# A change to a kernel

A Trainium2 kernel in Tile. Each change is traced through the code before it is run; then its result is given, and at the end why.

## The inputs

From the reference program:

~~~python
D_MODEL = 1024
BATCH = 1
SEQ = 512
DEPTH = 2
DEC_BATCH = 1
DEC_SEQ = 32
PAST_LEN = 1024
CHUNK = 64
N_A_LAYERS = DEPTH // 2
N_B_LAYERS = DEPTH - N_A_LAYERS
PLE_DIM = 256
D_FF = 2816
NORM_EPS = 1e-6
SSM_EXPAND = 2
D_INNER = SSM_EXPAND * D_MODEL
SSM_HEAD_DIM = 64
SSM_HEADS = D_INNER // SSM_HEAD_DIM
SSM_GROUPS = 4
SSM_HEADS_PER_GROUP = SSM_HEADS // SSM_GROUPS
D_STATE = 128
CONV_W = 4
CONV_DIM = D_INNER + 2 * SSM_GROUPS * D_STATE
IN_DIM = D_INNER + CONV_DIM + SSM_HEADS
SSD_CHUNK = CHUNK
SB_HEAD_DIM = 64
SB_HEADS = D_MODEL // SB_HEAD_DIM
SB_KV_HEADS = 4
SB_Q_PER_KV = SB_HEADS // SB_KV_HEADS
Q_BLOCK = 128
kernel_name = "yoco_mamba2_stickbreak_stream_step"
~~~

The reference program's inputs, by name, type and shape:

~~~text
x_prompt: float32 [1, 512, 1024]
x_sample: float32 [1, 32, 1024]
p_prompt: float32 [2, 1, 512, 256]
p_sample: float32 [2, 1, 32, 256]
state_ssm: float32 [1, 1, 32, 64, 128]
state_conv: float32 [1, 1, 3, 3072]
cache_k: float32 [1, 1024, 4, 64]
cache_v: float32 [1, 1024, 4, 64]
ffn_norm: float32 [2, 2, 1024]
ffn_w_gate: float32 [2, 2, 1024, 2816]
ffn_w_up: float32 [2, 2, 1024, 2816]
ffn_w_down: float32 [2, 2, 2816, 1024]
mix_norm: float32 [2, 1024]
ssm_w_in: float32 [1, 1024, 5152]
ssm_conv_w: float32 [1, 4, 3072]
ssm_conv_b: float32 [1, 3072]
ssm_dt_bias: float32 [1, 32]
ssm_a_log: float32 [1, 32]
ssm_d: float32 [1, 32]
ssm_norm: float32 [1, 2048]
ssm_w_out: float32 [1, 2048, 1024]
kv_norm: float32 [1024]
w_k: float32 [1024, 256]
w_v: float32 [1024, 256]
sb_w_q: float32 [1, 1024, 1024]
sb_w_o: float32 [1, 1024, 1024]
ple_norm: float32 [2, 1024]
ple_w_gate: float32 [2, 1024, 1024]
ple_w_proj: float32 [2, 256, 1024]
final_norm: float32 [1024]
~~~

## The kernel

This version passes the check below. Parts that the changes do not touch are left out, as marked.

~~~python
import concourse.bass as bass
import concourse.tile as tile
from concourse import mybir
F32 = mybir.dt.float32
F32R = mybir.dt.float32r
BF16 = mybir.dt.bfloat16
AF = mybir.ActivationFunctionType
ALU = mybir.AluOpType
P = 128
D = 1024
KC = D // P
TP = 512
TS = 32
T = TP + TS
H = T // 2
FF = 2816
NF = FF // P
GROUPS = ((0, 8), (8, 16), (16, 22))
NG = 4
NCH = 4
W = 547
SOFF = 515
# ... lines 23 to 33 stand in the diff
        pool = ctx.enter_context(tc.tile_pool(name="pool", bufs=1))
        def halves(ap):
            return ap.rearrange("p (a b) -> p a b", a=2)
        xg = {}
        def open_xg():
            xg["st"] = ExitStack()
            xg["pool"] = xg["st"].enter_context(tc.tile_pool(name="xg", bufs=1, side="right", reuse_waits="tile"))
        open_xg()
        ctx.callback(lambda: xg["st"].close())
        gains = const.tile([P, 10, KC], F32, name="gains")
        nc.sync.dma_start(gains, io["gains"])
        x = [pool.tile([P, T], F32, tag=f"x{c}", name=f"x{c}") for c in range(KC)]
        vecs = const.tile([P, 24 * 4 + 24 + 16 + 16 + 2], F32, name="vecs")
        nc.scalar.dma_start(vecs, io["vecs"])
# ... lines 48 to 54 left out
        nc.scalar.dma_start(hist, io["hist"])
        ones = const.tile([P, P], F32, name="ones")
        V.memset(ones, 1.0)
        epsb = const.tile([P, 1], F32, name="epsb")
        V.memset(epsb, EPS)
        ident = const.tile([P, P], F32, name="ident")
        G.affine_select(out=ident, in_=ones, compare_op=ALU.is_equal, fill=0.0, base=0, pattern=[[-1, P]], channel_multiplier=1)
        upper = const.tile([P, P], F32, name="upper")
        G.affine_select(out=upper, in_=ones, compare_op=ALU.is_ge, fill=0.0, base=0, pattern=[[1, P]], channel_multiplier=-1)
        identb = const.tile([P, P], BF16, name="identb")
        V.tensor_copy(identb, ident)
        def fetch_w(ap, n):
            raw = pool.tile([P, 1024], F32, tag="wraw", name="wraw", bufs=2)
            nc.sync.dma_start(raw[:, :n], ap)
            return raw
        def load_w(ap, n, eng=None, raw=None):
            if raw is None:
                raw = fetch_w(ap, n)
            hi = pool.tile([P, 1024], F32R, tag="whi", name="whi", bufs=2)
            S.activation(hi[:, :n], raw[:, :n], AF.Copy)
# ... lines 75 to 80 stand in the diff
            for k, (xh, xl) in enumerate(xs):
                wh = hi[:, off + k * P:off + (k + 1) * P]
                wl = lo[:, off + k * P:off + (k + 1) * P]
# ... lines 84 to 90 stand in the diff
            V.tensor_tensor(out=dst_lo, in0=src, in1=dst_hi.bitcast(F32), op=ALU.subtract)
        early = []
        for c in range(KC):
            if c in (0, 2):
                early.append(fetch_w(io["wgu"][0, 0, c // 2], 1024))
            nc.sync.dma_start(x[c], io["x"][:, c, :])
        class Norm:
            def __init__(self, name, ring=None, share=None):
                self.g = NORMS[name]
                self.name = name
                self.ring = ring
                self.share = share
                self.parts = [None] * KC
                self.acc = None
            def chunk(self, c):
                if self.ring is None:
                    h = xg["pool"].tile([P, T], F32R, tag=f"xh{c}", name=f"xh{c}")
                    l = xg["pool"].tile([P, T], F32R, tag=f"xl{c}", name=f"xl{c}")
                else:
                    h, l = self.ring()
                if self.share is None:
                    tag = "sq" if self.acc is not None else "acc"
                    sq = pool.tile([P, T], F32, tag=tag, name=tag, bufs=2 if tag == "sq" else 1)
                    S.activation(sq, x[c], AF.Square)
                    if self.acc is None:
                        self.acc = sq
                    else:
                        G.tensor_tensor(out=self.acc, in0=self.acc, in1=sq, op=ALU.add)
                gp = gains[:, self.g, c:c + 1]
                S.activation(h, x[c], AF.Identity, scale=gp)
                V.scalar_tensor_tensor(out=l, in0=x[c], scalar=gp, in1=h.bitcast(F32), op0=ALU.mult, op1=ALU.subtract)
                self.parts[c] = (h, l)
            def scale(self, psum):
                if self.share is not None:
                    self.r = self.share.r
                else:
                    self.r = rsqrt_of(psum, [self.acc], D)
                return self.r
        def rsqrt_of(psum, accs, n, tag="r"):
# ... lines 130 to 140 stand in the diff
            V.scalar_tensor_tensor(out=r, in0=m, scalar=1.5, in1=y, op0=ALU.add, op1=ALU.mult)
            return r
        def ffn(i, norm, after, psum, tmp, ring):
            r = None
            for lo_f, hi_f in GROUPS:
                hs = []
                for f in range(lo_f, hi_f):
                    wg = load_w(io["wgu"][i, f, 0], 1024, raw=early.pop(0) if early else None)
                    wu = load_w(io["wgu"][i, f, 1], 1024, raw=early.pop(0) if early else None)
                    pg = psum()
                    product(pg, wg, norm.parts)
                    if r is None:
                        r = norm.scale(psum)
                    pu = psum()
                    product(pu, wu, norm.parts)
                    rv = halves(r[:, :])
                    t = tmp.tile([P, T], F32, tag="ft", name="ft", bufs=2)
                    V.tensor_tensor(out=halves(t[:, :]), in0=pg[:, :, :H], in1=rv, op=ALU.mult)
                    S.activation(t, t, AF.Silu)
                    u = tmp.tile([P, T], F32, tag="fu", name="fu", bufs=2)
                    V.tensor_tensor(out=halves(u[:, :]), in0=pu[:, :, :H], in1=rv, op=ALU.mult)
                    G.tensor_tensor(out=u, in0=u, in1=t, op=ALU.mult)
                    h, l = ring()
                    split(h, l, u)
                    hs.append((h, l))
# ... lines 166 to 181 left out
        def ple(i, norm, after, psum, tmp):
            ps_in = ple_inputs(i, tmp)
            prj = tmp.tile([P, KC, T], F32, tag="plp", name="plp")
            for m in range(KC):
                if m % 4 == 0:
                    wp = load_w(io["wple"][i, m // 4], 1024)
                pp = psum()
# ... lines 189 to 203 left out
        def mamba(norm, after):
            with tc.tile_pool(name="mt", bufs=1, reuse_waits="tile") as tmp, \
                    tc.tile_pool(name="mp", bufs=2, space=bass.MemoryType.PSUM, reuse_waits="tile") as pm, \
                    tc.tile_pool(name="ma", bufs=4, space=bass.MemoryType.PSUM, reuse_waits="tile") as pa, \
                    tc.tile_pool(name="md", bufs=1, space=bass.MemoryType.DRAM) as pd:
                def psum():
                    return pm.tile([P, 2, 512], F32, tag="mm", name="mm")
# ... lines 211 to 301 left out
                def ssd(g, o):
                    y = tmp.tile([P, 4, T], F32, tag="y", name="y", bufs=1)
                    state = None
                    for c, (off, n) in enumerate(chunks):
# ... lines 306 to 333 left out
                            state = tmp.tile([P, 8, 64], F32, tag="st", name="st", bufs=3)
# ... lines 335 to 356 left out
                        new = tmp.tile([P, 8, 64], F32, tag="st", name="st", bufs=3)
# ... lines 358 to 369 left out
                def gnorm(g, y, z):
                    accs = []
                    for t in range(4):
# ... lines 373 to 378 left out
                        else:
                            accs = [sq]
                    rg = rsqrt_of(psum, accs, 512, tag="rg")
                    parts = []
# ... lines 383 to 390 left out
                def out_proj(g, parts):
                    for m in range(KC):
                        if m % 2 == 0:
                            wgt = load_w(io["wout"][g, m // 2], 1024)
# ... lines 395 to 401 left out
                for g in range(NG):
# ... lines 403 to 405 left out
                    if waiting is not None:
# ... lines 407 to 410 left out
        def keys(norm, psum, tmp, kvp):
            kT, vT, vtok, kk, kl = [], [], [], [], []
            r = None
            for a in range(2):
                for which, lst in ((0, kT), (1, vT)):
                    wgt = load_w(io["wkv"][which, a], 1024)
# ... lines 417 to 421 left out
                    V.tensor_tensor(out=halves(t[:, :]), in0=ps[:, :, :H], in1=halves(r[:, :]), op=ALU.mult)
                    nc.scalar.dma_start(io["kv_out"][which, a], t)
                    lst.append(t)
            for a in range(2):
                both = []
                low = kvp.tile([P, TP], F32R, name=f"kl{a}")
                for b in range(2):
                    own, other = slice(64 * b, 64 * b + 64), slice(64 - 64 * b, 128 - 64 * b)
                    t = kvp.tile([P, TP], F32R, name=f"kk{a}{b}")
                    S.activation(t[own, :], kT[a][own, :TP], AF.Copy)
                    V.tensor_tensor(out=low[own, :], in0=kT[a][own, :TP], in1=t[own, :].bitcast(F32), op=ALU.subtract)
                    S.activation(t[other, :], kT[a][own, :TP], AF.Copy)
                    both.append(t)
                kk.append(both)
                kl.append(low)
            for blk in range(5):
                n = P if blk < 4 else TS
                ps = psum()
                for a in range(2):
                    TE.transpose(ps[:n, 0, a * P:(a + 1) * P], vT[a][:, blk * P:blk * P + n], ident)
                t = kvp.tile([P, 256], F32, name=f"vt{blk}")
                V.tensor_copy(t[:n, :], ps[:n, 0, :256])
                vtok.append(t)
            return kT, kk, kl, vtok
        def attention(norm, after, kT, kk, kl, vtok):
# ... lines 447 to 480 stand in the diff
                    tri = tmp.tile([P, P], F32, name="tri")
                    G.affine_select(out=tri, in_=ones, compare_op=ALU.is_ge, fill=0.0, base=0, pattern=[[-1, P]], channel_multiplier=1)
                    V.tensor_scalar(ntri, tri, -1.0, None, op0=ALU.mult)
                    V.tensor_scalar(nones, ones, -1.0, None, op0=ALU.mult)
# ... lines 485 to 621 stand in the diff
            pp = st.enter_context(tc.tile_pool(name="fp", bufs=4, space=bass.MemoryType.PSUM, reuse_waits="tile"))
            def psum():
                return pp.tile([P, 2, 512], F32, tag="mm", name="mm")
            def ring():
                return (tmp.tile([P, T], F32R, tag="hh", name="hh", bufs=12),
                        tmp.tile([P, T], F32R, tag="hl", name="hl", bufs=12))
            return st, psum, tmp, ring
        n00 = Norm("f00")
        for c in range(KC):
            n00.chunk(c)
        st, psum, tmp, ring = phase()
        nm0 = Norm("m0")
        ffn(0, n00, nm0.chunk, psum, tmp, ring)
        st.close()
        n01 = Norm("f01")
        mamba(nm0, n01.chunk)
        kvp = ctx.enter_context(tc.tile_pool(name="kvp", bufs=1, reuse_waits="tile"))
        st, psum, tmp, ring = phase()
        np0 = Norm("p0", ring=ring)
        ffn(1, n01, np0.chunk, psum, tmp, ring)
        nkv = Norm("kv")
        ple(0, np0, nkv.chunk, psum, tmp)
        kvs = keys(nkv, psum, tmp, kvp)
        n10 = Norm("f10", share=nkv)
        for c in range(KC):
# ... lines 647 to 652 left out
        st, psum, tmp, ring = phase()
# ... lines 654 to 656 left out
        def last(c):
# ... lines 658 to 663 left out
                V.tensor_tensor(out=fin["acc"], in0=fin["acc"], in1=sq, op=ALU.add)
# ... lines 665 to 671 left out
def kernel(**inputs):
# ... lines 673 to 679 left out
    def rows(v):
# ... lines 681 to 707 left out
    wq = g["sb_w_q"][0].reshape(D, 2, 2, 4, 64).transpose(0, 1, 3, 2, 4).reshape(D, D)
    a["wq"] = units(wq)
    wo = g["sb_w_o"][0].reshape(2, 2, 4, 64, D).transpose(0, 2, 1, 3, 4).reshape(D, D)
# ... lines 711 to 717 left out
    arrays, io = {}, {}
    for name, v in a.items():
        v = np.ascontiguousarray(v)
        arrays["in_" + name] = v
        io[name] = nc.dram_tensor("in_" + name, v.shape, mybir.dt.from_np(v.dtype), kind="ExternalInput").ap()
    for name, shape in outs.items():
        io[name] = nc.dram_tensor("out_" + name, shape, F32, kind="ExternalOutput").ap()
# ... lines 725 to 731 left out
    kv = r["out_kv_out"].transpose(0, 3, 1, 2).reshape(2, T, 4, 64)
# ... lines 733 to 735 left out
~~~

## The check

Each version is built for the chip and then run in the instruction-level simulator with its race detector on. The run must end, and the outputs must be finite and agree with the reference within bounds. A version can fail by a data race, a semaphore race, a deadlock, NaN or inf, wrong values, a read of memory that it has not written, or a refusal by the build. The simulator fills memory that was never written with NaN and refuses most reads of bytes that still belong to an earlier tile. Tile gives a tile its slot at its first write; tiles of one tag take their slots in the order in which the code first writes them, while other ready work may be reordered; a deadlock over slots is found when the kernel is built.

## Change 1, to the kernel above

~~~diff
--- before.py
+++ after.py
@@ -23,11 +23,90 @@
 PAST = 1024
 EPS = 1e-6
 BIG = -1.0e30
-SP = 5
+NZ, NF1, NSP, NZT, NAT, NRUN = 6, 1, 8, 4, 4, 4
+ORDERED = "TVSG"
 NORMS = {"f00": 0, "f01": 1, "f10": 2, "f11": 3, "m0": 4, "m1": 5, "kv": 6, "p0": 7, "p1": 8, "fin": 9}
+class Plan:
+    LAG = 0.2
+    def __init__(self, slots):
+        self.busy = dict.fromkeys("TVSG", 0.0)
+        self.slots = {k: [0.0] * n for k, n in slots.items()}
+        self.events, self.chains = {}, []
+    def add(self, rank, chain):
+        c = {"rank": rank, "gen": chain, "t": 0.0, "on": None, "at": 0.0}
+        self.step(c)
+    def step(self, c):
+        for req in c["gen"]:
+            kind = req[0]
+            if kind == "put":
+                self.slots[req[1]].append(c["t"])
+            elif kind == "set":
+                self.events[req[1]] = c["t"]
+            elif kind == "sleep":
+                c["t"] += req[1]
+            elif kind == "spawn":
+                n = {"rank": c["rank"], "gen": req[1], "t": c["t"], "on": c["on"]}
+                self.step(n)
+            else:
+                c["req"] = req
+                if c not in self.chains:
+                    self.chains.append(c)
+                    self.chains.sort(key=lambda v: v["rank"])
+                return
+        if c in self.chains:
+            self.chains.remove(c)
+    def start(self, c):
+        kind, t = c["req"][0], c["t"]
+        if kind == "get":
+            free = self.slots[c["req"][1]]
+            return max(t, min(free)) if free else None
+        if kind == "wait":
+            when = [self.events.get(e) for e in c["req"][1:]]
+            return None if None in when else max([t] + when)
+        return max(t + (self.LAG if kind != c["on"] else 0.0), self.busy[kind])
+    def run(self):
+        while self.chains:
+            best = None
+            for c in self.chains:
+                t = self.start(c)
+                if t is not None and (best is None or t < best[0] - 1e-9):
+                    best = t, c
+            assert best is not None, [(c["rank"], c["req"][:2]) for c in self.chains]
+            t, c = best
+            kind = c["req"][0]
+            if kind == "get":
+                free = self.slots[c["req"][1]]
+                free.remove(min(free))
+                c["t"] = t
+            elif kind == "wait":
+                if t > c["t"]:
+                    c["on"] = None
+                c["t"] = t
+            else:
+                c["req"][2]()
+                c["t"] = self.busy[kind] = t + c["req"][1]
+                c["on"] = kind
+            self.step(c)
+def t_ns(n):
+    return n / 2400.0
+def s_ns(n, psum=False):
+    return n / 1200.0 + (0.052 if psum else 0.094)
+def v_ns(n):
+    return n / 960.0 + 0.069
 def _body(tc, io):
     nc = tc.nc
-    V, S, G, TE = nc.vector, nc.scalar, nc.gpsimd, nc.tensor
+    ordered = set()
+    class Engine:
+        def __init__(self, name, engine):
+            self.name, self.engine = name, engine
+        def __getattr__(self, op):
+            def emit(*args, **kw):
+                ins = getattr(self.engine, op)(*args, **kw)
+                if self.name in ordered:
+                    tc.keep_in_program_order(ins)
+                return ins
+            return emit
+    V, S, G, TE = (Engine(n, e) for n, e in (("V", nc.vector), ("S", nc.scalar), ("G", nc.gpsimd), ("T", nc.tensor)))
     from contextlib import ExitStack
     with ExitStack() as ctx:
         const = ctx.enter_context(tc.tile_pool(name="const", bufs=1))
@@ -75,6 +154,8 @@
             lo = pool.tile([P, 1024], F32R, tag="wlo", name="wlo", bufs=2)
             (eng or V).tensor_tensor(out=lo[:, :n], in0=raw[:, :n], in1=hi[:, :n].bitcast(F32), op=ALU.subtract)
             return hi, lo
+        def sides(ps):
+            return [p[:, :H] for p in ps] if isinstance(ps, list) else [ps[:, 0, :H], ps[:, 1, :H]]
         def product(ps, wgt, xs, first=True, last=True, off=0):
             hi, lo = wgt
             n = len(xs)
@@ -84,7 +165,7 @@
                 steps = ((wh, xh), (wh, xl), (wl, xh))
                 for j, (w, v) in enumerate(steps):
                     for a in range(2):
-                        TE.matmul(ps[:, a, :H], w, v[:, a * H:(a + 1) * H],
+                        TE.matmul(sides(ps)[a], w, v[:, a * H:(a + 1) * H],
                                   start=first and k == 0 and j == 0, stop=last and k == n - 1 and j == 2)
         def split(dst_hi, dst_lo, src):
             S.activation(dst_hi, src, AF.Copy)
@@ -130,11 +211,14 @@
             ps = psum()
             for i, acc in enumerate(accs):
                 for a in range(2):
-                    TE.matmul(ps[:, a, :H], ones, acc[:, a * H:(a + 1) * H], start=i == 0, stop=i == len(accs) - 1)
+                    TE.matmul(sides(ps)[a], ones, acc[:, a * H:(a + 1) * H], start=i == 0, stop=i == len(accs) - 1)
             y = pool.tile([P, T], F32, tag="sq", name="ry", bufs=2)
-            S.activation(halves(y[:, :]), ps[:, :, :H], AF.Abs_reciprocal_sqrt, bias=epsb, scale=1.0 / n)
             m = pool.tile([P, T], F32, tag="sq", name="rm", bufs=2)
-            V.tensor_scalar(halves(m[:, :]), ps[:, :, :H], -0.5 / n, -0.5 * EPS, op0=ALU.mult, op1=ALU.add)
+            pairs = [(slice(i * H, (i + 1) * H), p) for i, p in enumerate(sides(ps))] if isinstance(ps, list) else [(slice(0, T), None)]
+            for cols, p in pairs:
+                src, dst = (ps[:, :, :H], halves) if p is None else (p, lambda v: v)
+                S.activation(dst(y[:, cols]), src, AF.Abs_reciprocal_sqrt, bias=epsb, scale=1.0 / n)
+                V.tensor_scalar(dst(m[:, cols]), src, -0.5 / n, -0.5 * EPS, op0=ALU.mult, op1=ALU.add)
             V.tensor_tensor(out=m, in0=m, in1=y, op=ALU.mult)
             V.tensor_tensor(out=m, in0=m, in1=y, op=ALU.mult)
             r = pool.tile([P, T], F32, tag=tag, name=tag)
@@ -447,34 +531,28 @@
             with ExitStack() as keep, \
                     tc.tile_pool(name="ap", bufs=1, space=bass.MemoryType.PSUM, reuse_waits="tile") as pp:
                 qp = keep.enter_context(tc.tile_pool(name="aq", bufs=1, reuse_waits="tile"))
-                def psum(tag="mm"):
-                    return pp.tile([P, 2, 512], F32, tag=tag, name=tag, bufs=2 if tag == "z" else 1)
                 qT = [qp.tile([P, 4, T], F32, name=f"qT{a}") for a in range(2)]
-                def queries(a):
-                    for c in range(4 * a, 4 * a + 4):
-                        wgt = load_w(io["wq"][c], 1024)
-                        ps = psum("z" if c in (1, 2) else "mm")
-                        product(ps, wgt, norm.parts)
-                        if c == 0:
-                            norm.scale(lambda: psum("z"))
-                        V.scalar_tensor_tensor(out=halves(qT[a][:, c % 4, :]), in0=ps[:, :, :H], scalar=0.125,
-                                               in1=halves(norm.r[:, :]), op0=ALU.mult, op1=ALU.mult)
-                def mix(a, tmp, tags):
-                    parts = []
-                    for e in range(4):
-                        h = tmp.tile([P, T], F32R, name=f"oh{a}{e}")
-                        l = tmp.tile([P, T], F32R, name=f"ol{a}{e}")
-                        for i in range(2):
-                            cols = slice(i * H, (i + 1) * H)
-                            split(h[:, cols], l[:, cols], qT[a][:, e, cols])
-                        parts.append((h, l))
-                    for m in range(KC):
-                        wgt = load_w(io["wo"][m, :, 512 * a:512 * a + 512], 512)
-                        ps = psum(tags[m % len(tags)])
-                        product(ps, wgt, parts)
-                        V.tensor_tensor(out=halves(x[m][:, :]), in0=ps[:, :, :H], in1=halves(x[m][:, :]), op=ALU.add)
-                        if a == 1:
-                            after(m)
+                def bank(tag, bufs=1):
+                    return pp.tile([P, 512], F32, tag=tag, name=tag, bufs=bufs)
+                def two():
+                    return [bank("z", NZ), bank("z", NZ)]
+                def half_product(ps, wgt, parts, i, k0, k1):
+                    hi, lo = wgt
+                    for k in range(k0, k1):
+                        xh, xl = parts[k]
+                        wh, wl = hi[:, k * P:(k + 1) * P], lo[:, k * P:(k + 1) * P]
+                        for j, (w, v) in enumerate(((wh, xh), (wh, xl), (wl, xh))):
+                            TE.matmul(ps[:, :H], w, v[:, i * H:(i + 1) * H], start=k == 0 and j == 0,
+                                      stop=k == len(parts) - 1 and j == 2)
+                def query(a, e, i, ps):
+                    cols = slice(i * H, (i + 1) * H)
+                    V.scalar_tensor_tensor(out=qT[a][:, e, cols], in0=ps[:, :H], scalar=0.125, in1=norm.r[:, cols],
+                                           op0=ALU.mult, op1=ALU.mult)
+                def mixed(m, i, ps):
+                    cols = slice(i * H, (i + 1) * H)
+                    V.tensor_tensor(out=x[m][:, cols], in0=ps[:, :H], in1=x[m][:, cols], op=ALU.add)
+                def outputs(tmp, a):
+                    return [(tmp.tile([P, T], F32R, name=f"oh{a}{e}"), tmp.tile([P, T], F32R, name=f"ol{a}{e}")) for e in range(4)]
                 with tc.tile_pool(name="at", bufs=1, reuse_waits="tile") as tmp:
                     ntri = tmp.tile([P, P], F32R, name="ntri")
                     nones = tmp.tile([P, P], F32R, name="nones")
@@ -485,137 +563,308 @@
                     mask = tmp.tile([P, 4, P], BF16, name="mask")
                     G.memset(mask, 0.0)
                     G.affine_select(out=mask, in_=mask, compare_op=ALU.is_gt, fill=BIG, base=0, pattern=[[0, 4], [1, P]], channel_multiplier=-1)
-                    masks = tmp.tile([TS, 8, TS], BF16, name="masks")
+                    masks = tmp.tile([TS, 16, TS], BF16, name="masks")
                     G.memset(masks, 0.0)
-                    G.affine_select(out=masks, in_=masks, compare_op=ALU.is_gt, fill=BIG, base=0, pattern=[[0, 8], [1, TS]], channel_multiplier=-1)
+                    G.affine_select(out=masks, in_=masks, compare_op=ALU.is_gt, fill=BIG, base=0, pattern=[[0, 16], [1, TS]], channel_multiplier=-1)
                     mask = mask[:, :, :].rearrange("p a b -> p (a b)")
                     masks = masks[:, :, :].rearrange("p a b -> p (a b)")
-                    def query_parts(a):
-                        qq = []
+                    ax = {}
+                    qq = {}
+                    def own(b):
+                        return slice(64 * b, 64 * b + 64), slice(64 - 64 * b, 128 - 64 * b)
+                    def query_tiles(a, tp):
                         for b in range(2):
-                            own, other = slice(64 * b, 64 * b + 64), slice(64 - 64 * b, 128 - 64 * b)
-                            t = tmp.tile([P, 4, TP], F32R, tag=f"qq{b}", name=f"qq{b}")
-                            for e in range(4):
-                                S.activation(t[own, e, :], qT[a][own, e, :TP], AF.Copy)
-                                V.tensor_tensor(out=t[other, e, :], in0=qT[a][own, e, :TP], in1=t[own, e, :].bitcast(F32), op=ALU.subtract)
-                            qq.append(t)
-                        return qq
+                            qq[a, b] = tp.tile([P, 4, TP], F32R, name=f"qq{a}{b}")
+                    def query_high(a, b, e):
+                        mine, _ = own(b)
+                        S.activation(qq[a, b][mine, e, :], qT[a][mine, e, :TP], AF.Copy)
+                    def query_low(a, b, e):
+                        mine, other = own(b)
+                        V.tensor_tensor(out=qq[a, b][other, e, :], in0=qT[a][mine, e, :TP], in1=qq[a, b][mine, e, :].bitcast(F32),
+                                        op=ALU.subtract)
+                    def add(out, lhsT, rhs, start=False, stop=False):
+                        TE.matmul(out, lhsT, rhs, start=start, stop=stop, skip_group_check=True)
                     turn = [0]
                     def softplus(t, z):
                         turn[0] += 1
                         if turn[0] % 2:
-                            S.activation(t, z, AF.Abs)
-                            S.activation(t, t, AF.Exp, scale=-1.0)
-                            S.activation(t, t, AF.Ln, bias=1.0)
-                            V.scalar_tensor_tensor(out=t, in0=z, scalar=0.0, in1=t, op0=ALU.max, op1=ALU.add)
+                            yield "S", s_ns(512, True), lambda: S.activation(t, z, AF.Abs)
+                            yield "S", s_ns(512), lambda: S.activation(t, t, AF.Exp, scale=-1.0)
+                            yield "S", s_ns(512), lambda: S.activation(t, t, AF.Ln, bias=1.0)
+                            yield "V", v_ns(512), lambda: V.scalar_tensor_tensor(out=t, in0=z, scalar=0.0, in1=t, op0=ALU.max, op1=ALU.add)
                         else:
-                            V.tensor_scalar(t, z, 40.0, None, op0=ALU.min)
-                            S.activation(t, t, AF.Exp)
-                            S.activation(t, t, AF.Ln, bias=1.0)
-                            V.tensor_tensor(out=t, in0=z, in1=t, op=ALU.max)
-                    def parts_tile(width):
-                        return (tmp.tile([P, 2, width], F32R, tag="sh", name="sh", bufs=SP),
-                                tmp.tile([P, 2, width], F32R, tag="sl", name="sl", bufs=SP))
-                    def halve(sh, sl, t):
-                        G.tensor_scalar(sh, t, 1.0, 0.0, op0=ALU.mult, op1=ALU.add)
-                        V.tensor_tensor(out=sl, in0=t, in1=sh.bitcast(F32), op=ALU.subtract)
-                    def add(out, lhsT, rhs, start=False, stop=False):
-                        TE.matmul(out, lhsT, rhs, start=start, stop=stop, skip_group_check=True)
-                    def cum(out, n, b, later, sh, sl):
-                        for n2, h2, l2 in later:
-                            add(out, nones[:n2, :n], h2[:n2, b, :])
-                            add(out, nones[:n2, :n], l2[:n2, b, :])
-                        add(out, ntri[:n, :n], sh[:n, b, :])
-                        add(out, ntri[:n, :n], sl[:n, b, :], stop=True)
-                    def prompt(a, qb, qq):
-                        later = []
-                        po = pp.tile([P, 512], F32, tag="o", name="o", bufs=2)
-                        cols = slice(qb * P, (qb + 1) * P)
-                        for kb in range(qb, -1, -1):
-                            keys = slice(kb * P, (kb + 1) * P)
-                            ps = psum("z")
-                            sh, sl = parts_tile(512)
-                            at = tmp.tile([P, 2, 512], F32, tag="at", name="at", bufs=2)
+                            yield "V", v_ns(512), lambda: V.tensor_scalar(t, z, 40.0, None, op0=ALU.min)
+                            yield "S", s_ns(512), lambda: S.activation(t, t, AF.Exp)
+                            yield "S", s_ns(512), lambda: S.activation(t, t, AF.Ln, bias=1.0)
+                            yield "V", v_ns(512), lambda: V.tensor_tensor(out=t, in0=z, in1=t, op=ALU.max)
+                    def halve(t, sh, sl):
+                        yield "G", 0.588, lambda: G.tensor_scalar(sh, t, 1.0, 0.0, op0=ALU.mult, op1=ALU.add)
+                        yield "V", v_ns(512), lambda: V.tensor_tensor(out=sl, in0=t, in1=sh.bitcast(F32), op=ALU.subtract)
+                    def parts_tile():
+                        return (tmp.tile([P, 512], F32R, tag="sh", name="sh", bufs=NSP),
+                                tmp.tile([P, 512], F32R, tag="sl", name="sl", bufs=NSP))
+                    class Stream:
+                        def __init__(self, name, last, halves):
+                            self.name, self.last, self.halves = name, last, halves
+                            self.run, self.sums, self.at, self.out = {}, {}, {}, None
+                        def block(self, kb, b):
+                            last = self.last
+                            yield "wait", *self.needs(kb)
+                            yield "get", "s"
+                            yield "get", "z"
+                            ps = bank("z", NZ)
+                            n, cost, logits = self.logits(kb, b, ps)
+                            yield "T", cost, logits
+                            keep_run = kb == last and last > 1
+                            if keep_run:
+                                yield "get", "run"
+                                t = self.run[b] = tmp.tile([P, 512], F32, tag="run", name="run", bufs=NRUN)
+                                if n < P:
+                                    yield "G", 0.5, lambda: G.memset(t, 0.0)
+                            else:
+                                yield "get", "zt"
+                                t = tmp.tile([P, 512], F32, tag="zt", name="zt", bufs=NZT)
+                            yield from softplus(t[:n], ps[:n])
+                            sh, sl = parts_tile()
+                            yield from halve(t, sh, sl)
+                            if kb == last:
+                                self.sums[kb, b] = sh, sl
+                                yield "set", (self.name, kb, b)
+                                if not keep_run:
+                                    yield "put", "zt"
+                            elif kb > 0:
+                                yield "spawn", self.passed(kb, b, t)
+                            else:
+                                yield "put", "zt"
+                            if kb < last:
+                                yield "wait", (self.name, kb + 1, b)
+                                later = self.sums[kb + 1, b]
+                                def ahead():
+                                    add(ps, nones, later[0])
+                                    add(ps, nones, later[1])
+                                yield "T", 2 * t_ns(512), ahead
+                            def within():
+                                add(ps[:n], ntri[:n, :n], sh[:n])
+                                add(ps[:n], ntri[:n, :n], sl[:n], stop=True)
+                            yield "T", 2 * t_ns(512), within
+                            if kb < last or last == 0:
+                                yield "put", "s"
+                            if kb < last:
+                                yield "put", "s"
+                            number = self.first + last - kb
+                            if number >= NAT // 2:
+                                yield "wait", ("mixed", number - NAT // 2)
+                            at = self.at[kb, b] = tmp.tile([P, 512], F32, tag="at", name="at", bufs=NAT)
+                            yield "S", s_ns(512, True), lambda: S.activation(at[:n], ps[:n], AF.Exp)
+                            yield "put", "z"
+                            yield "set", (self.name, "at", kb, b)
+                        def passed(self, kb, b, t):
+                            yield "wait", (self.name, kb + 1, b)
+                            run = self.run[b]
+                            yield "get", "s"
+                            yield "G", 1.225, lambda: G.tensor_tensor(out=run, in0=run, in1=t, op=ALU.add)
+                            yield "put", "zt"
+                            sh, sl = parts_tile()
+                            yield from halve(run, sh, sl)
+                            self.sums[kb, b] = sh, sl
+                            yield "set", (self.name, kb, b)
+                            if kb == 1:
+                                yield "put", "run"
+                        def mix(self, kb):
+                            yield "wait", *[(self.name, "at", kb, b) for b in range(self.halves)]
+                            number = self.first + self.last - kb
+                            if number:
+                                yield "wait", ("mixed", number - 1)
+                            if kb == self.last:
+                                yield "get", "o"
+                                self.out = bank("o")
+                            yield self.values(kb)
+                            yield "set", ("mixed", number)
+                            if kb == 0:
+                                yield self.result()
+                                yield "put", "o"
+                                yield "set", ("o", self.name)
+                    class Prompt(Stream):
+                        def __init__(self, a, qb):
+                            super().__init__((a, qb), qb, 2)
+                            self.a, self.cols = a, slice(qb * P, (qb + 1) * P)
+                        def needs(self, kb):
+                            return [("q", self.a)]
+                        def logits(self, kb, b, ps):
+                            a, keys, rows = self.a, slice(kb * P, (kb + 1) * P), slice(64 * b, 64 * b + 64)
+                            def emit():
+                                zq = ps.rearrange("p (e q) -> p e q", e=4)
+                                add(zq, kk[a][b][:, keys], qq[a, b][:, :, self.cols], start=True)
+                                add(zq, kl[a][rows, keys], qq[a, b][rows, :, self.cols])
+                                if kb == self.last:
+                                    add(ps, identb, mask)
+                            return P, (3 if kb == self.last else 2) * t_ns(512), emit
+                        def values(self, kb):
+                            def emit():
+                                for b in range(2):
+                                    kv = 2 * self.a + b
+                                    add(self.out[64 * b:64 * b + 64, :], vtok[kb][:, kv * 64:kv * 64 + 64], self.at[kb, b],
+                                        start=kb == self.last, stop=kb == 0)
+                            return "T", 4 * t_ns(512), emit
+                        def result(self):
+                            return "V", v_ns(512), lambda: V.tensor_copy(qT[self.a][:, :, self.cols],
+                                                                         self.out.rearrange("p (e q) -> p e q", e=4))
+                    class Sample(Stream):
+                        def __init__(self):
+                            super().__init__("s", PAST // P, 1)
+                            self.cache = {}
+                        def needs(self, kb):
+                            return [("q", 1)] + ([("cache", kb)] if kb < self.last else [])
+                        def load(self):
+                            yield "wait", "ax"
+                            for kb in range(self.last - 1, -1, -1):
+                                yield "get", "cache"
+                                kc = ax["pool"].tile([P, 2, P], F32, tag="kc", name="kc", bufs=3)
+                                nc.sync.dma_start(kc, io["kc"][:, :, kb * P:(kb + 1) * P])
+                                vc = ax["pool"].tile([P, 256], F32, tag="vc", name="vc", bufs=3)
+                                nc.sync.dma_start(vc, io["vc"][:, kb, :])
+                                self.cache[kb] = kc, vc
+                                yield "spawn", self.loaded(kb)
+                        def loaded(self, kb):
+                            yield "sleep", 4.0
+                            yield "set", ("cache", kb)
+                        def logits(self, kb, b, ps):
+                            new = kb == self.last
+                            n = TS if new else P
+                            def emit():
+                                for a in range(2):
+                                    for b in range(2):
+                                        rows = slice(64 * b, 64 * b + 64)
+                                        key = kT[a][rows, TP:T] if new else self.cache[kb][0][rows, a, :]
+                                        at = 256 * b + 128 * a
+                                        add(ps[:n, at:at + P].rearrange("p (e q) -> p e q", e=4), key, qT[a][rows, :, TP:T], start=a + b == 0)
+                                if new:
+                                    add(ps[:n], identb[:n, :n], masks)
+                            return n, (5 if new else 4) * t_ns(512), emit
+                        def values(self, kb):
+                            new = kb == self.last
+                            n = TS if new else P
+                            def emit():
+                                for a in range(2):
+                                    for b in range(2):
+                                        kv, at = 2 * a + b, 256 * b + 128 * a
+                                        vv = vtok[4][:TS, kv * 64:kv * 64 + 64] if new else self.cache[kb][1][:, kv * 64:kv * 64 + 64]
+                                        add(self.out[64 * b:64 * b + 64, a * P:(a + 1) * P], vv, self.at[kb, 0][:n, at:at + P],
+                                            start=new and a == 0, stop=kb == 0)
+                            return "T", 2 * t_ns(512), emit
+                        def result(self):
+                            def emit():
+                                for a in range(2):
+                                    V.tensor_copy(qT[a][:, :, TP:T], self.out[:, a * P:(a + 1) * P].rearrange("p (e q) -> p e q", e=4))
+                            return "V", 2 * v_ns(128), emit
+                        def mix(self, kb):
+                            yield from super().mix(kb)
+                            if kb < self.last:
+                                yield "put", "cache"
+                    def weights(name, aps, n):
+                        for k, ap in enumerate(aps):
+                            yield "get", "w"
+                            hi = pool.tile([P, 1024], F32R, tag="whi", name="whi", bufs=2)
+                            lo = pool.tile([P, 1024], F32R, tag="wlo", name="wlo", bufs=2)
+                            raw = fetch_w(ap, n)
+                            yield "sleep", 4.0
+                            yield "S", s_ns(n), lambda: S.activation(hi[:, :n], raw[:, :n], AF.Copy)
+                            yield "V", v_ns(n), lambda: V.tensor_tensor(out=lo[:, :n], in0=raw[:, :n], in1=hi[:, :n].bitcast(F32), op=ALU.subtract)
+                            loaded[name, k] = hi, lo
+                            yield "set", (name, k)
+                    loaded = {}
+                    def dense(name, count, parts, done):
+                        for k in range(count):
+                            yield "wait", (name, k)
+                            for i in range(2):
+                                yield "get", "f"
+                                ps = bank("f", NF1)
+                                for c in range(len(parts)):
+                                    yield "T", 3 * t_ns(H) + 0.01, lambda: half_product(ps, loaded[name, k], parts, i, c, c + 1)
+                                yield "spawn", leave(done, k, i, ps)
+                            yield "put", "w"
+                    def leave(done, k, i, ps):
+                        yield "V", v_ns(H), lambda: done(k, i, ps)
+                        yield "put", "f"
+                        yield "set", (done.__name__, k, i)
+                    def later_queries():
+                        def q1(k, i, ps):
+                            query(1, k, i, ps)
+                        yield from dense("wq", 4, norm.parts, q1)
+                        xg["st"].close()
+                        ax["pool"] = keep2.enter_context(tc.tile_pool(name="ax", bufs=1, reuse_waits="tile"))
+                        query_tiles(1, ax["pool"])
+                        yield "set", "ax"
+                    def later_query_parts():
+                        for e in range(4):
+                            yield "wait", "ax", ("q1", e, 0), ("q1", e, 1)
                             for b in range(2):
-                                rows = slice(64 * b, 64 * b + 64)
-                                z = ps[:, b, :]
-                                zq = z.rearrange("p (e q) -> p e q", e=4)
-                                add(zq, kk[a][b][:, keys], qq[b][:, :, cols], start=True)
-                                add(zq, kl[a][rows, keys], qq[b][rows, :, cols])
-                                if kb == qb:
-                                    add(z, identb, mask)
-                                t = tmp.tile([P, 512], F32, tag="zt", name="zt", bufs=3)
-                                softplus(t, z)
-                                halve(sh[:, b, :], sl[:, b, :], t)
-                            for b in range(2):
-                                cum(ps[:, b, :], P, b, later, sh, sl)
-                                S.activation(at[:, b, :], ps[:, b, :], AF.Exp)
-                            later.append((P, sh, sl))
-                            for b in range(2):
-                                kv = 2 * a + b
-                                add(po[64 * b:64 * b + 64, :], vtok[kb][:, kv * 64:kv * 64 + 64], at[:, b, :],
-                                    start=kb == qb, stop=kb == 0)
-                        V.tensor_copy(qT[a][:, :, cols], po[:, :].rearrange("p (e q) -> p e q", e=4))
-                    def sample(ax):
-                        later = []
-                        po = pp.tile([P, 512], F32, tag="o", name="o", bufs=2)
-                        run = ax.tile([P, 2, 256], F32, name="run")
-                        G.memset(run, 0.0)
-                        for kb in range(PAST // P, -1, -1):
-                            new = kb == PAST // P
-                            n = TS if new else P
-                            if not new:
-                                kc = ax.tile([P, 2, P], F32, tag="kc", name="kc", bufs=3)
-                                nc.scalar.dma_start(kc, io["kc"][:, :, kb * P:(kb + 1) * P])
-                                vc = ax.tile([P, 256], F32, tag="vc", name="vc", bufs=3)
-                                nc.scalar.dma_start(vc, io["vc"][:, kb, :])
-                            ps = psum("z")
-                            for a in range(2):
-                                for b in range(2):
-                                    rows = slice(64 * b, 64 * b + 64)
-                                    key = kT[a][rows, TP:T] if new else kc[rows, a, :]
-                                    add(ps[:n, b, a * P:(a + 1) * P].rearrange("p (e q) -> p e q", e=4), key, qT[a][rows, :, TP:T], start=a == 0)
-                            if new:
-                                for b in range(2):
-                                    add(ps[:n, b, :256], identb[:n, :n], masks)
-                            z = ps[:n, :, :256]
-                            t = tmp.tile([P, 2, 256], F32, tag="zt", name="zt", bufs=3)
-                            softplus(t[:n], z)
-                            sh, sl = parts_tile(256)
-                            halve(sh[:n], sl[:n], t[:n])
-                            for b in range(2):
-                                cum(ps[:n, b, :256], n, b, later, sh, sl)
-                            at = tmp.tile([P, 2, 256], F32, tag="at", name="at", bufs=2)
-                            S.activation(at[:n], z, AF.Exp)
-                            if kb > 0:
-                                G.tensor_tensor(out=run[:n], in0=run[:n], in1=t[:n], op=ALU.add)
-                                rh, rl = parts_tile(256)
-                                halve(rh, rl, run)
-                                later = [(P, rh, rl)]
-                            for a in range(2):
-                                for b in range(2):
-                                    kv = 2 * a + b
-                                    vv = vtok[4][:TS, kv * 64:kv * 64 + 64] if new else vc[:, kv * 64:kv * 64 + 64]
-                                    add(po[64 * b:64 * b + 64, a * P:(a + 1) * P], vv, at[:n, b, a * P:(a + 1) * P],
-                                        start=new and a == 0, stop=kb == 0)
-                        for a in range(2):
-                            V.tensor_copy(qT[a][:, :, TP:T], po[:, a * P:(a + 1) * P].rearrange("p (e q) -> p e q", e=4))
-                    queries(0)
+                                yield "S", s_ns(512), lambda: query_high(1, b, e)
+                                yield "V", v_ns(512), lambda: query_low(1, b, e)
+                        yield "set", ("q", 1)
+                    def first_mix():
+                        yield "wait", ("o", "s"), *[("o", (0, qb)) for qb in range(4)]
+                        parts = outputs(ax["pool"], 0)
+                        for e, (h, l) in enumerate(parts):
+                            for i in range(2):
+                                cols = slice(i * H, (i + 1) * H)
+                                src = qT[0][:, e, cols]
+                                yield "S", s_ns(H), lambda: S.activation(h[:, cols], src, AF.Copy)
+                                yield "V", v_ns(H), lambda: V.tensor_tensor(out=l[:, cols], in0=src, in1=h[:, cols].bitcast(F32), op=ALU.subtract)
+                        def m0(k, i, ps):
+                            mixed(k, i, ps)
+                        yield from dense("wo", KC, parts, m0)
+                    for e in range(4):
+                        wgt = load_w(io["wq"][e], 1024)
+                        ps = two()
+                        product(ps, wgt, norm.parts)
+                        if e == 0:
+                            norm.scale(two)
+                        for i in range(2):
+                            query(0, e, i, ps[i])
                     tc.keep_in_program_order(S.preload_act_table_set("natural_log_exp_and_others"))
-                    qq = query_parts(0)
-                    for qb in (3, 0, 2, 1):
-                        prompt(0, qb, qq)
-                    queries(1)
-                    xg["st"].close()
-                    with tc.tile_pool(name="ax", bufs=1, reuse_waits="tile") as ax:
-                        sample(ax)
-                        qq = query_parts(1)
-                        for qb in (3, 0, 2, 1):
-                            prompt(1, qb, qq)
-                        mix(0, ax, ("mm",))
+                    query_tiles(0, tmp)
+                    for e in range(4):
+                        for b in range(2):
+                            query_high(0, b, e)
+                            query_low(0, b, e)
+                    ordered.update(ORDERED)
+                    with ExitStack() as keep2:
+                        plan = Plan({"z": NZ, "f": NF1, "o": 1, "s": NSP, "zt": NZT, "run": NRUN, "cache": 3, "w": 2})
+                        plan.events["q", 0] = 0.0
+                        sample = Sample()
+                        streams = [Prompt(0, 3), Prompt(0, 0), Prompt(0, 2), Prompt(0, 1), sample,
+                                   Prompt(1, 3), Prompt(1, 0), Prompt(1, 2), Prompt(1, 1)]
+                        number = 0
+                        for st in streams:
+                            st.first = number
+                            for kb in range(st.last, -1, -1):
+                                plan.add(number + 0.5, st.mix(kb))
+                                for b in range(st.halves):
+                                    plan.add(number + 0.1 * b, st.block(kb, b))
+                                number += 1
+                        plan.add(40, sample.load())
+                        plan.add(50, weights("wq", [io["wq"][c] for c in range(4, KC)], 1024))
+                        plan.add(60, later_query_parts())
+                        plan.add(70, later_queries())
+                        plan.add(80, weights("wo", [io["wo"][m, :, :512] for m in range(KC)], 512))
+                        plan.add(90, first_mix())
+                        plan.run()
+                    ordered.clear()
                 open_xg()
                 op = keep.enter_context(tc.tile_pool(name="ao", bufs=1, reuse_waits="tile"))
-                mix(1, op, ("mm", "z", "z"))
+                parts = outputs(op, 1)
+                for i in range(2):
+                    cols = slice(i * H, (i + 1) * H)
+                    for e, (h, l) in enumerate(parts):
+                        split(h[:, cols], l[:, cols], qT[1][:, e, cols])
+                for m in range(KC):
+                    wgt = load_w(io["wo"][m, :, 512:], 512)
+                    ps = two()
+                    product(ps, wgt, parts)
+                    for i in range(2):
+                        mixed(m, i, ps[i])
+                    after(m)
         def phase():
             st = ExitStack()
             tmp = st.enter_context(tc.tile_pool(name="ff", bufs=1, reuse_waits="tile"))
~~~

### Trace

1. The hunks, in order.
- Constants and `Plan`: `SP` becomes `NZ, NF1, NSP, NZT, NAT, NRUN = 6, 1, 8, 4, 4, 4`. A build-time list scheduler appears, with tokens for slots.
- `Engine`: wraps V, S, G, TE and pins instructions to program order while `ordered` is filled.
- `sides`, `product`, `rsqrt_of`: accept a list of two one-bank tiles.
- Attention PSUM: tag `z` 6 banks, `f` 1, `o` 1, each `[P, 512]` F32.
- Masks: `masks` grows to `[TS, 16, TS]`.
- `Stream.block`, `passed`, `mix`: tags `sh`, `sl`, `zt`, `run`, `at`.
- `Prompt` and `Sample`: logits and values. The sample logits now fill one bank instead of two half banks.
- `weights`, `dense`, `leave`: tags `wraw`, `whi`, `wlo`, `f`.
- Later queries: `xg` closes, `ax` opens and holds `kc`, `vc`, `qq10`, `qq11`, `oh`, `ol`.
- Tail: second output product through `two()`.

2. PSUM space. A `[P, 512]` F32 tile is 2048 bytes, one bank. 6 + 1 + 1 = 8 banks, all that exist. `two()` takes two of six in the first queries, and `norm.scale(two)` two more. The space closes exactly.

3. `rsqrt_of` with a list: the columns are 0:272 and 272:544, `y` and `m` are each filled by both pairs before `V.tensor_tensor(out=m, ...)`. All 544 columns are written.

4. Do the deferred lambdas read stale loop variables? `run` calls `c["req"][2]()` before `self.step(c)` resumes the generator, so `c`, `k`, `ps`, `b` and `e` still hold the values at the yield. `leave(done, k, i, ps)` binds its arguments at the call. Closed.

5. `zt` and `run`. For Prompt(0,3), kb=3: `keep_run` is true and `t` is a `run` tile. For kb=2, `passed` waits for (name, 3, b), adds `t` into `run`, puts `zt`, then splits `run` into new `sh`, `sl`. At kb=1 it puts `run` after the last split. At kb=0 `zt` is put after `halve`. For qb=0 and qb=1 the first block puts `zt` after `halve`. Each put follows the last access.

6. `s` tokens. Prompt(0,3) kb=3 takes one per half and does not put it. kb=2 takes one, reads `sums[3, b]` in `ahead`, and puts two. `passed(2)` takes one, released by kb=1. kb=0 puts its own and that of `sums[1, b]`. The count balances. First trip: eight tokens go to kb=3, 2, 1, 0, and six `z` to kb=3, 2, 1. kb=2 needs only the sums of kb=3, so it frees four tokens, and `passed(2)` is already asking at its lower rank. No cycle appears here.

7. `at`. Four tiles. Number 2 waits for `("mixed", 0)`, number 3 for `("mixed", 1)`, so at most two numbers of two tiles live. `mix` runs in number order, which also covers the single `o` bank.

8. Weights: "wq" takes one `w`, "wo" takes the second at time 0 and keeps it until the last phase. Can wq 1 to 3 still load? Each of the first three `put`s by `dense("wq")` meets both requests at equal time, and rank 50 beats rank 80, so wq proceeds through one slot. For Tile this needs the freed slot to be reused while the other stays held, which is how slots from a free pool work. Closed.

9. Sample, new block: n = 32. `G.memset(t, 0.0)` fills 128 rows before softplus writes `t[:32]`, so `halve(t, ...)` and the later full-height `nones` matmuls read written rows. Softplus reads all 512 columns of `ps[:32]`; the four products cover columns 0, 128, 256, 384, each 128 wide. The mask has 16 × 32 = 512 columns. Closed.

10. Written bits for those products: `start=a + b == 0` only on the first. It clears the bank in the quadrants written, and the other three find clear bits at disjoint columns and overwrite. The Trainium skill's PSUM page gives this as a working idiom. The values are right if the writes do not meet.

11. Do the writes meet? The lines are
`rows = slice(64 * b, 64 * b + 64)`
`at = 256 * b + 128 * a`
`add(ps[:n, at:at + P]..., key, qT[a][rows, :, TP:T], start=a + b == 0)`.
The order is (a=0,b=0) partitions 0:64, columns 0:128; (0,1) partitions 64:128, columns 256:384; (1,0) partitions 0:64, columns 128:256; (1,1) partitions 64:128, columns 384:512. Contraction is 64 rows each, so b=0 uses row tile 0 and b=1 row tile 64. All four write the same 2 KiB bank and the same output quadrants (all four at n=128, quadrant 0 at n=32).
The removed code wrote `ps[:n, b, a * P:(a + 1) * P]`, with `b` choosing the bank, so row tile 0 and row tile 64 never shared one.

12. What orders neighbour matmuls? Both are on TensorE. The tensor-engine page of the Trainium skill says matmuls in different row groups overlap, starting about 4 ns apart, although they finish in order. The PSUM page says different row tiles may not access one PSUM bank at the same time, that software must separate them, and that two such writes of one tiling mode into one bank and quadrant raise the collision at 4 or more columns. Here there are 128 columns. `keep_in_program_order` gives queue order only, and Tile adds no more between two neighbouring TensorE instructions that write one tile. Nothing lies between (0,0) and (0,1). This is a PSUM bank conflict in each of the nine sample blocks.

13. Do the prompts share it? In `Prompt.logits`, one bank sees `kk[a][b][:, keys]` over 128 rows, then `kl[a][rows, keys]` over one 64-row tile, then full height again. Two separate row tiles never meet in the bank of one block. `Sample.values` splits the output by partitions 64b with one row range, thus column tiles, which the page allows.

14. SBUF space at the `ax` phase. `at`: 3584 small + 16384 `qq` + 8192 `zt` + 8192 `run` + 32768 `sh`/`sl` + 8192 = 77312. `ax`: 6144 + 16384 + 17408 = 39936. `x` 17408, `pool` tags 35456, `qT` 17408, `kk`/`kl`/`vtok` 17408, `kT` 4352, printed constants about 2760. Sum 212040, against about 212,800. `vT` would add 4352 if it lives in `kvp`, but its allocation (lines 417 to 421) and `hist` are left out. A refusal for space is possible and cannot be decided.

15. `ps.rearrange` and `self.out.rearrange` act on a tile rather than a slice, where older lines write `po[:, :].rearrange`. Whether a tile has that method is not shown. It stays a small build risk.

16. Weighing. The token accounting, closures, written rows and written bits hold. Two build risks rest on unseen facts. The fault that the printed lines establish is in `Sample.logits`: adjacent matmuls from row tiles 0 and 64 into one `z` bank with nothing between them, where the earlier layout gave each its own bank. The forecast is a PSUM bank conflict reported as a race, at the first sample block.

Verdict before the run: it fails with a data race (chance of passing: 30 in 100).

### Result

The version failed with a data race.

~~~text
PsumBankConflict: PSUM bank conflict (core 0): PE WRITE(z_19099) and the earlier PE WRITE(z_19099) both use PSUM bank 4, partitions 0-31, and nothing orders them: the earlier instruction is PE instruction #13910 and engine PE is only synchronized with PE instructions through #13885. PSUM collision: two Tensor Engine matmuls from different row tiles (stationary operands at SBUF partitions 0 and 64, tiling mode 64x32) write the same PSUM bank quadrant (partitions 0-31 and 0-31) without ordering. The PE array runs different row tiles of one tiling mode concurrently; on trn2 this is NRT error 1004 (PSUM_COLLISION) at 4 or more fp32 columns per matmul and silently wrong sums at 1-2 columns.
Prior Instruction I-19105 :  PE Matmult out=[dt.float32@z_19099_set:[[512, 32], [1, 128]]] in=[dt.float32@qT0_18125_set+512:[[2176, 64], [544, 4], [1, 32]], dt.float32@kv00_13922_set+512:[[544, 64], [1, 32]]] start_tensor_calc=True stop_tensor_calc=False tile_size=(64, 32) tile_position=(0, 0) 
Current Instruction I-19106 :  PE Matmult out=[dt.float32@z_19099_set+256:[[512, 32], [1, 128]]] in=[dt.float32@qT0_18125_set+139776:[[2176, 64], [544, 4], [1, 32]], dt.float32@kv00_13922_set+35328:[[544, 64], [1, 32]]] start_tensor_calc=False stop_tensor_calc=False tile_size=(64, 32) tile_position=(64, 0) 
~~~

## Trying a fix

Steps 11 and 12 found it: I-19105 and I-19106 are the (a=0, b=0) and (0, 1) products of `Sample.logits`, at positions (0, 0) and (64, 0), both in `z_19099`, bank 4. Each `b` needs its own bank again; a gate keeps six enough.

~~~diff
--- before.py
+++ after.py
@@ -601,8 +601,9 @@
                         yield "G", 0.588, lambda: G.tensor_scalar(sh, t, 1.0, 0.0, op0=ALU.mult, op1=ALU.add)
                         yield "V", v_ns(512), lambda: V.tensor_tensor(out=sl, in0=t, in1=sh.bitcast(F32), op=ALU.subtract)
-                    def parts_tile():
-                        return (tmp.tile([P, 512], F32R, tag="sh", name="sh", bufs=NSP),
-                                tmp.tile([P, 512], F32R, tag="sl", name="sl", bufs=NSP))
+                    def parts_tile(width):
+                        return (tmp.tile([P, width], F32R, tag="sh", name="sh", bufs=NSP),
+                                tmp.tile([P, width], F32R, tag="sl", name="sl", bufs=NSP))
                     class Stream:
+                        width = 512
                         def __init__(self, name, last, halves):
                             self.name, self.last, self.halves = name, last, halves
@@ -610,8 +611,9 @@
                         def block(self, kb, b):
                             last = self.last
-                            yield "wait", *self.needs(kb)
+                            gate = self.first + last - kb - NZ // 2
+                            yield "wait", *self.needs(kb), *([("mixed", gate)] if gate >= 0 else [])
                             yield "get", "s"
                             yield "get", "z"
-                            ps = bank("z", NZ)
+                            ps = bank("z", NZ)[:, :self.width]
                             n, cost, logits = self.logits(kb, b, ps)
                             yield "T", cost, logits
@@ -619,12 +621,12 @@
                             if keep_run:
                                 yield "get", "run"
-                                t = self.run[b] = tmp.tile([P, 512], F32, tag="run", name="run", bufs=NRUN)
+                                t = self.run[b] = tmp.tile([P, self.width], F32, tag="run", name="run", bufs=NRUN)
                                 if n < P:
                                     yield "G", 0.5, lambda: G.memset(t, 0.0)
                             else:
                                 yield "get", "zt"
-                                t = tmp.tile([P, 512], F32, tag="zt", name="zt", bufs=NZT)
+                                t = tmp.tile([P, self.width], F32, tag="zt", name="zt", bufs=NZT)
                             yield from softplus(t[:n], ps[:n])
-                            sh, sl = parts_tile()
+                            sh, sl = parts_tile(self.width)
                             yield from halve(t, sh, sl)
                             if kb == last:
@@ -655,5 +657,5 @@
                             if number >= NAT // 2:
                                 yield "wait", ("mixed", number - NAT // 2)
-                            at = self.at[kb, b] = tmp.tile([P, 512], F32, tag="at", name="at", bufs=NAT)
+                            at = self.at[kb, b] = tmp.tile([P, self.width], F32, tag="at", name="at", bufs=NAT)
                             yield "S", s_ns(512, True), lambda: S.activation(at[:n], ps[:n], AF.Exp)
                             yield "put", "z"
@@ -665,5 +667,5 @@
                             yield "G", 1.225, lambda: G.tensor_tensor(out=run, in0=run, in1=t, op=ALU.add)
                             yield "put", "zt"
-                            sh, sl = parts_tile()
+                            sh, sl = parts_tile(self.width)
                             yield from halve(run, sh, sl)
                             self.sums[kb, b] = sh, sl
@@ -711,6 +713,8 @@
                                                                          self.out.rearrange("p (e q) -> p e q", e=4))
                     class Sample(Stream):
+                        width = 256
                         def __init__(self):
                             super().__init__("s", PAST // P, 1)
+                            self.halves = 2
                             self.cache = {}
                         def needs(self, kb):
@@ -733,13 +737,11 @@
                             n = TS if new else P
                             def emit():
+                                rows = slice(64 * b, 64 * b + 64)
                                 for a in range(2):
-                                    for b in range(2):
-                                        rows = slice(64 * b, 64 * b + 64)
-                                        key = kT[a][rows, TP:T] if new else self.cache[kb][0][rows, a, :]
-                                        at = 256 * b + 128 * a
-                                        add(ps[:n, at:at + P].rearrange("p (e q) -> p e q", e=4), key, qT[a][rows, :, TP:T], start=a + b == 0)
+                                    key = kT[a][rows, TP:T] if new else self.cache[kb][0][rows, a, :]
+                                    add(ps[:n, a * P:(a + 1) * P].rearrange("p (e q) -> p e q", e=4), key, qT[a][rows, :, TP:T], start=a == 0)
                                 if new:
-                                    add(ps[:n], identb[:n, :n], masks)
-                            return n, (5 if new else 4) * t_ns(512), emit
+                                    add(ps[:n], identb[:n, :n], masks[:, :256])
+                            return n, (3 if new else 2) * t_ns(512), emit
                         def values(self, kb):
                             new = kb == self.last
@@ -748,7 +750,7 @@
                                 for a in range(2):
                                     for b in range(2):
-                                        kv, at = 2 * a + b, 256 * b + 128 * a
+                                        kv = 2 * a + b
                                         vv = vtok[4][:TS, kv * 64:kv * 64 + 64] if new else self.cache[kb][1][:, kv * 64:kv * 64 + 64]
-                                        add(self.out[64 * b:64 * b + 64, a * P:(a + 1) * P], vv, self.at[kb, 0][:n, at:at + P],
+                                        add(self.out[64 * b:64 * b + 64, a * P:(a + 1) * P], vv, self.at[kb, b][:n, a * P:(a + 1) * P],
                                             start=new and a == 0, stop=kb == 0)
                             return "T", 2 * t_ns(512), emit
~~~

Each sample bank now sees one 64-row tile, and every column read is written: 256 of 256. Sample blocks now take two tokens like prompts. The gate leaves three unmixed numbers, hence at most six `z` banks, and `at` still holds two numbers of two tiles. Tile sizes grow nowhere. The remaining risks are a token cycle in the longer sample stream and a second race that this one hid; passing is somewhat likelier than failing. Chance of passing: 66 in 100.

The patched version passed the check.

The run confirms that the patched version passes; it was not run on a chip. The patch cures the fault: in each sample block's bank all the 64-row matmuls come from one row tile, and the other matmuls there span 32 or 128 rows, which is not that tiling mode. It gives up the packing of a sample block into one bank and the 512-wide sample steps, and the gate limits how far blocks run ahead. Half of `masks` is now unread. No run left the gate out, so its need is not proven.

## Why change 1 failed

Matmuls from different row tiles of one tiling mode may not write one PSUM bank quadrant unless something orders them; queue order does not. The rule stands in the message and on the Trainium skill's PSUM page. Before the change, `ps[:n, b, a * P:(a + 1) * P]` protected these lines: `b` chose the bank. A chip would be harmed: at 128 columns both sources give error 1004.

The trace in hindsight. Steps 11 and 12 decided it; they named the very pair in the first sample block, and the recount of their columns and row tiles agrees.

The failing version was built and ran, so the space doubt of step 14 and the `rearrange` doubt of step 15 are settled, as is a build-time slot deadlock in steps 6 to 8. Step 14 rested on left-out lines for `vT` and `hist`; step 15 rested on a guess about the tile object.

The pass of the patched version shows that no other fault within the check's reach lay behind this one in the lines it keeps.

To carry over. When a change packs matmul outputs that formerly lay in separate banks into one PSUM bank, list each matmul's operand start partition and height; any two that nothing orders, from different row tiles of one tiling mode on a shared quadrant, conflict; separate banks, a real order, or one full-height contraction with zero padding are cures.
